# A change to a kernel

A Trainium2 kernel in Tile for eight cores. Each change is traced through the code before it is run; then its result is given, and at the end why.

## The inputs

From the reference program:

~~~python
D_MODEL = 1024
BATCH = 1
SEQ = 256
DEPTH = 1
RET_HEADS = 8
RET_DK = 64
RET_DV = 128
RET_CHUNK = 128
DIFF_HEADS = 8
DIFF_DK = 64
DIFF_DV = 2 * DIFF_DK
Q_BLOCK = 128
EPS = 1e-6
RET_QK = RET_HEADS * RET_DK
RET_V = RET_HEADS * RET_DV
DIFF_QK = DIFF_HEADS * 2 * DIFF_DK
DIFF_V = DIFF_HEADS * DIFF_DV
IN_SPLITS = (RET_QK, RET_QK, RET_V, RET_V, DIFF_QK, DIFF_QK, DIFF_V, DIFF_V, D_MODEL, D_MODEL)
N_IN = 2 * RET_QK + 2 * RET_V + 2 * DIFF_QK + 2 * DIFF_V + 2 * D_MODEL
DEPTH_2 = 2
N_A = DEPTH_2 // 2
N_B = DEPTH_2 - N_A
N_HEADS = 16
HEAD_DIM = D_MODEL // N_HEADS
D_FF = 2816
CONV_WIDTH = 31
RMS_EPS = 1e-6
LN_EPS = 1e-5
HALF_STEP = 0.5
_drawn_inputs = setup_float32
def setup_float32(seed=0):
    out = dict(first_inputs(seed))
    for name, value in second_inputs(seed + 1).items():
        if name != "x":
            out[name + "_2"] = value
    return out
def setup_float32(seed=0):
    import zlib
    import numpy as np
    out = dict(_drawn_inputs(seed))
    spreads = {}
    factors = {'ret_norm_g': 8.0,
     'diff_q_norm_g': 8.0,
     'diff_k_norm_g': 8.0,
     'diff_lq1': 200.0,
     'diff_lk1': 46.352,
     'diff_lq2': 8.0,
     'diff_lk2': 8.0,
     'diff_sub_norm_g': 8.0,
     'ffn1_norm_2': 5.305,
     'mix_norm_2': 4.666,
     'ffn2_norm_2': 6.256,
     'conv_b_pw1_2': 32.222,
     'conv_b_dw_2': 22.959,
     'conv_ln_g_2': 19.764,
     'conv_ln_b_2': 39.9,
     'conv_b_pw2_2': 28.198,
     'kv_norm_2': 18.5,
     'final_norm_2': 25.778}
    for name, (base, spread) in spreads.items():
        noise = np.random.default_rng([zlib.crc32(name.encode()), seed]).standard_normal(out[name].shape)
        drawn = base * np.exp(spread * noise) if base else spread * noise
        out[name] = __import__('jax').numpy.asarray(drawn.astype(out[name].dtype))
    for name, factor in factors.items():
        out[name] = (out[name] * factor).astype(out[name].dtype)
    return out
def setup_inputs():
    return {k: jnp.asarray(v).astype(jnp.bfloat16) for k, v in setup_float32(0).items()}
~~~

## The kernel

This version passes the check below.

~~~python
import math
import ml_dtypes
import numpy as np
import concourse.bass as bass
from concourse import mybir
ALL = ("core_a", "core_b", "hbm")
BF = mybir.dt.bfloat16
F16 = mybir.dt.float16
F32 = mybir.dt.float32
OP = mybir.AluOpType
AF = mybir.ActivationFunctionType
AX = mybir.AxisListType
GROUPS = [list(range(8))]
def input_shard_spec():
    return {
        "ret_norm_g": (None, ALL),
        "diff_sub_norm_g": (None, ALL),
        "ret_w_o": (None, None, ALL),
        "diff_w_o": (None, None, ALL),
        "w_out": (None, ALL, None),
        "ffn1_w_gate_2": (None, None, ALL),
        "ffn1_w_up_2": (None, None, ALL),
        "ffn1_w_down_2": (None, ALL, None),
        "ffn2_w_gate_2": (None, None, ALL),
        "ffn2_w_up_2": (None, None, ALL),
        "ffn2_w_down_2": (None, ALL, None),
        "conv_w_dw_2": (None, None, ALL),
        "conv_b_dw_2": (None, ALL),
        "conv_ln_g_2": (None, ALL),
        "conv_ln_b_2": (None, ALL),
        "conv_w_pw2_2": (None, ALL, None),
        "attn_w_q_2": (None, None, ALL),
        "attn_w_o_2": (None, ALL, None),
    }
def _tables():
    p = np.arange(128)
    ident = np.eye(128)
    rev = np.eye(128)[::-1]
    maskr = np.where(127 - p[None, :] >= p[:, None], -1e30, 0.0)
    sel = (p[:, None] % 16 == np.arange(16)[None, :]).astype(np.float64)
    sel2 = (p[:, None] // 8 == np.arange(16)[None, :]).astype(np.float64)
    consts = np.concatenate([ident, rev, maskr, sel, sel2], 1).astype(ml_dtypes.bfloat16)
    rtab = np.zeros((8, 128, 256), np.float16)
    btab = np.zeros((8, 128, 256), ml_dtypes.bfloat16)
    for h in range(8):
        lg = math.log1p(-(2.0 ** (-5.0 - h)))
        d = (p[None, :] - p[:, None]).astype(np.float64)
        rtab[h, :, 0:128] = np.exp((d + 128) * lg) * 0.125
        rtab[h, :, 128:256] = np.where(d >= 0, np.exp(np.maximum(d, 0) * lg), 0.0) * 0.125
        slope = 2.0 ** (-(h + 1))
        e = (p[:, None] - p[None, :]).astype(np.float64)
        btab[h, :, 0:128] = (-slope * (e + 128)).astype(ml_dtypes.bfloat16)
        btab[h, :, 128:256] = np.where(e >= 0, -slope * e, -1e30).astype(ml_dtypes.bfloat16)
    return consts, rtab, btab
R_RET, R_SUB, R_LQ, R_LK = range(4)
NE = 4
R_F1, R_MIX, R_F2, R_KV, R_FIN, R_BP2, R_BDW, R_LNG, R_LNB, R_BA, R_BG = (
    0, 16, 32, 48, 56, 64, 72, 73, 74, 75, 76)
NV = 77
def kernel(tc, ins, outs):
    nc = tc.nc
    out = outs[0]
    V, S, T, G = nc.vector, nc.scalar, nc.tensor, nc.gpsimd
    consts_np, rtab_np, btab_np = _tables()
    d_const = nc.inline_tensor(consts_np, name="ktab_const")
    d_rtab = nc.inline_tensor(rtab_np, name="ktab_ret")
    d_btab = nc.inline_tensor(btab_np, name="ktab_bias")
    with (
        tc.sbuf_pool(name="wp", bufs=1) as wp,
        tc.sbuf_pool(name="overlay", bufs=1) as ov,
        tc.sbuf_pool(name="work", bufs=2) as sp,
        tc.psum_pool(name="ps", bufs=1) as pp,
    ):
        def W(shape, dt, name):
            return wp.tile(shape, dt, name=name)
        ov_next = [0, 0]
        def O(shape, dt, name, late=0):
            size = int(np.prod(shape[1:])) * mybir.dt.size(dt)
            off = ov_next[late]
            ov_next[late] = off + (size + 31) // 32 * 32
            return ov.tile(shape, dt, name=name, offset=off)
        def psA(shape, dt=F32):
            return pp.tile(shape, dt, name="psA", tag="A", bufs=3)
        def psB(shape, dt=F32):
            return pp.tile(shape, dt, name="psB", tag="B", bufs=2)
        def psC(shape, dt=F32):
            return pp.tile(shape, dt, name="psC", tag="C", bufs=2)
        cst = W([128, 416], BF, "cst")
        nc.scalar.dma_start(out=cst[:], in_=d_const[:, :])
        vecn = W([8, 128], BF, "vecn")
        nc.scalar.dma_start(out=vecn[:], in_=ins["norm_g"][0].rearrange("(k p) -> k p", p=128))
        xt = O([128, 2, 1024], BF, "xt")
        for t in range(2):
            nc.sync.dma_start(out=xt[:, t, :], in_=ins["x"][0, 128 * t:128 * t + 128, :])
        pid = nc.sync.partition_id()
        vecq = W([2, 128], BF, "vecq")
        vece = W([NE, 128], BF, "vece")
        vec = W([NV, 128], BF, "vec")
        def vrow(tile_, r, n, src, eng=nc.gpsimd, cols=slice(0, 128)):
            eng.dma_start(out=tile_[r:r + n, cols], in_=src)
        for off in (0, 64):
            c_ = slice(off, off + 64)
            vrow(vecq, 0, 1, ins["diff_q_norm_g"][:, :], nc.scalar, cols=c_)
            vrow(vecq, 1, 1, ins["diff_k_norm_g"][:, :], nc.scalar, cols=c_)
            vrow(vece, R_LQ, 1, ins["diff_lq2" if off else "diff_lq1"][:, :], cols=c_)
            vrow(vece, R_LK, 1, ins["diff_lk2" if off else "diff_lk1"][:, :], cols=c_)
        vrow(vece, R_RET, 1, ins["ret_norm_g"][:, :])
        vrow(vece, R_SUB, 1, ins["diff_sub_norm_g"][:, :])
        vecd = W([31, 128], BF, "vecd")
        vrow(vecd, 0, 31, ins["conv_w_dw_2"][0])
        vrow(vec, R_F1, 16, ins["ffn1_norm_2"][:, :].rearrange("l (k p) -> (l k) p", p=128))
        vrow(vec, R_MIX, 16, ins["mix_norm_2"][:, :].rearrange("l (k p) -> (l k) p", p=128))
        vrow(vec, R_F2, 16, ins["ffn2_norm_2"][:, :].rearrange("l (k p) -> (l k) p", p=128))
        vrow(vec, R_KV, 8, ins["kv_norm_2"][:].rearrange("(k p) -> k p", p=128))
        vrow(vec, R_FIN, 8, ins["final_norm_2"][:].rearrange("(k p) -> k p", p=128))
        vrow(vec, R_BP2, 8, ins["conv_b_pw2_2"][0].rearrange("(k p) -> k p", p=128))
        vrow(vec, R_BDW, 1, ins["conv_b_dw_2"][:, :])
        vrow(vec, R_LNG, 1, ins["conv_ln_g_2"][:, :])
        vrow(vec, R_LNB, 1, ins["conv_ln_b_2"][:, :])
        w_in = ins["w_in"]
        def wcols(tile_ap, src, off, n, mul=128):
            nc.sync.dma_start(
                out=tile_ap,
                in_=src[:, bass.ds(pid * mul + off, n)].rearrange("(k p) c -> p k c", p=128),
            )
        w_qk_r = O([128, 8, 128], BF, "w_qk_r")
        w_qkd = O([128, 8, 256], BF, "w_qkd")
        w_v = O([128, 8, 256], BF, "w_v")
        w_gt = O([128, 8, 256], BF, "w_gt")
        w_mg = O([128, 8, 256], BF, "w_mg")
        wcols(w_qkd[:, :, 0:128], w_in[0], 3072, 128)
        wcols(w_qkd[:, :, 128:256], w_in[0], 4096, 128)
        wcols(w_qk_r[:, :, 0:64], w_in[0], 0, 64, 64)
        wcols(w_qk_r[:, :, 64:128], w_in[0], 512, 64, 64)
        wcols(w_v[:, :, 0:128], w_in[0], 1024, 128)
        wcols(w_v[:, :, 128:256], w_in[0], 5120, 128)
        rtab = W([128, 256], F16, "rtab")
        btab = W([128, 256], BF, "btab")
        nc.sync.dma_start(out=btab[:], in_=d_btab[bass.ds(pid, 1), :, :].rearrange("a p c -> p (a c)"))
        nc.sync.dma_start(out=rtab[:], in_=d_rtab[bass.ds(pid, 1), :, :].rearrange("a p c -> p (a c)"))
        xo = W([32, 1024], BF, "xo")
        for t in range(2):
            nc.sync.dma_start(out=xo[16 * t:16 * t + 16, :], in_=ins["x"][0, bass.ds(pid * 16 + 128 * t, 16), :])
        wcols(w_gt[:, :, 0:128], w_in[0], 2048, 128)
        wcols(w_gt[:, :, 128:256], w_in[0], 6144, 128)
        wcols(w_mg[:, :, 0:128], w_in[0], 7168, 128)
        wcols(w_mg[:, :, 128:256], w_in[0], 8192, 128)
        w_ro = O([128, 8, 128], BF, "w_ro")
        w_do = O([128, 8, 128], BF, "w_do")
        nc.sync.dma_start(out=w_ro[:], in_=ins["ret_w_o"][0].rearrange("(k p) c -> p k c", p=128))
        nc.sync.dma_start(out=w_do[:], in_=ins["diff_w_o"][0].rearrange("(k p) c -> p k c", p=128))
        w_out = W([128, 1024], BF, "w_out")
        nc.sync.dma_start(out=w_out[:], in_=ins["w_out"][0])
        vrow(vec, R_BA, 1, ins["conv_b_pw1_2"][:, bass.ds(pid * 128, 128)], nc.sync)
        vrow(vec, R_BG, 1, ins["conv_b_pw1_2"][:, bass.ds(pid * 128 + 1024, 128)], nc.sync)
        pending = []
        def later(dst, src):
            pending.append((dst, src))
        def release(after=None):
            if pending:
                dst, src = pending.pop(0)
                ld = nc.sync.dma_start(out=dst, in_=src)
                if after is not None:
                    tc.add_manual_dep(
                        ld.ins,
                        after.ins.name,
                        mybir.DependencyInfo(mybir.DependencyClass.Sync, mybir.DependencyReason.DATA),
                        reason="load in a gap between exchanges",
                    )
        def load_ffn(nm, i):
            mk = (lambda *a: O(*a, late=1)) if i else W
            wg = mk([128, 8, 352], BF, f"wg_{nm}{i}")
            wu = mk([128, 8, 352], BF, f"wu_{nm}{i}")
            wd = mk([128, 3, 1024], BF, f"wd_{nm}{i}")
            for w_, src in ((wg, ins[f"{nm}_w_gate_2"]), (wu, ins[f"{nm}_w_up_2"])):
                for k in range(2):
                    later(w_[:, 4 * k:4 * k + 4, :], src[i, 512 * k:512 * k + 512, :].rearrange("(k p) c -> p k c", p=128))
            for k in range(2):
                later(wd[:, k, :], ins[f"{nm}_w_down_2"][i, 128 * k:128 * k + 128, :])
            later(wd[0:96, 2, :], ins[f"{nm}_w_down_2"][i, 256:352, :])
            return wg, wu, wd
        def latercols(dst, src, off, n):
            for k in range(2):
                rows = slice(512 * k, 512 * k + 512)
                sl_ = src[rows, :] if off is None else src[rows, bass.ds(pid * n + off, n)]
                later(dst[:, 4 * k:4 * k + 4, :], sl_.rearrange("(k p) c -> p k c", p=128))
        wf = {}
        wf["ffn1", 0] = load_ffn("ffn1", 0)
        w_pa = W([128, 8, 128], BF, "w_pa")
        w_pg = W([128, 8, 128], BF, "w_pg")
        latercols(w_pa, ins["conv_w_pw1_2"][0], 0, 128)
        latercols(w_pg, ins["conv_w_pw1_2"][0], 1024, 128)
        w_p2 = W([128, 1024], BF, "w_p2")
        later(w_p2[:], ins["conv_w_pw2_2"][0])
        while pending:
            release()
        wf["ffn2", 0] = load_ffn("ffn2", 0)
        w_k = W([128, 8, 128], BF, "w_k")
        w_vv = W([128, 8, 128], BF, "w_vv")
        w_q = W([128, 8, 128], BF, "w_q")
        w_ao = W([128, 1024], BF, "w_ao")
        identb = cst[:, 0:128]
        rev = cst[:, 128:256]
        maskr = cst[:, 256:384]
        sel = cst[:, 384:400]
        sel2 = cst[:, 400:416]
        nc.scalar.preload_act_table_set("natural_log_exp_and_others")
        onesb = W([128, 128], BF, "onesb")
        V.memset(onesb[:], 1.0)
        ident16 = W([128, 128], F16, "ident16")
        rev16 = W([128, 128], F16, "rev16")
        ident32 = W([128, 128], F32, "ident32")
        V.tensor_copy(ident32[:], identb)
        V.tensor_copy(ident16[:], identb)
        V.tensor_copy(rev16[:], rev)
        ones32 = W([128, 128], F32, "ones32")
        zeros = W([128, 256], F32, "zeros")
        V.memset(ones32[:], 1.0)
        V.memset(zeros[:], 0.0)
        dps = pp.tile([128, 4, 128], F32, name="dps", tag="D", bufs=1)
        def warm(n, rhs=None):
            if rhs is None:
                rhs = onesb[:].unsqueeze(1).to_broadcast([128, 4, 128])
            for _ in range(n):
                T.matmul(dps[:, 0:rhs.shape[1]] if len(rhs.shape) == 3 else dps[:].rearrange("p a b -> p (a b)")[:, 0:rhs.shape[1]], lhsT=onesb[:], rhs=rhs, start=True, stop=True)
        warm(7)
        gn = W([128, 8], F32, "gn")
        vc0 = W([128, NE], F32, "vc0")
        vc = W([128, NV], F32, "vc")
        def vcol(dst, src, n):
            vps = psC([128, 128], BF)
            T.transpose(vps[:, 0:n], src[0:n, :], identb[0:n, 0:n])
            V.tensor_copy(dst[:], vps[:, 0:n])
        vcol(gn, vecn, 8)
        gq = W([128, 2], F32, "gq")
        vcol(gq, vecq, 2)
        gk8 = W([128, 1], F32, "gk8")
        V.tensor_scalar(gk8[:], gq[:, 1:2], 8.0, None, op0=OP.mult)
        def col(r, n=1):
            return vc[:, r:r + n]
        I32 = mybir.dt.int32
        def rsqrt_steps(v, shape, tag):
            y = sp.tile(shape, F32, name="rsy" + tag)
            h = sp.tile(shape, F32, name="rsh" + tag)
            a = sp.tile(shape, F32, name="rsa" + tag)
            V.tensor_scalar(a[:].bitcast(I32), v.bitcast(I32), 1, None, op0=OP.logical_shift_right)
            V.tensor_scalar(h[:], v, -0.5, None, op0=OP.mult)
            yield
            V.tensor_scalar(y[:].bitcast(I32), a[:].bitcast(I32), -1.0, float(0x5F3759DF), op0=OP.mult, op1=OP.add)
            yield
            for it in range(2):
                if shape[1] == 1:
                    V.scalar_tensor_tensor(a[:], y[:], h[:], y[:], op0=OP.mult, op1=OP.mult)
                else:
                    V.tensor_tensor(a[:], y[:], y[:], op=OP.mult)
                    yield
                    V.tensor_tensor(a[:], a[:], h[:], op=OP.mult)
                yield
                V.scalar_tensor_tensor(y[:] if it == 0 else v, a[:], 1.5, y[:], op0=OP.add, op1=OP.mult)
                yield
        def rsqrt_act(v):
            S.activation(v, v, AF.Ln)
            S.activation(v, v, AF.Exp, scale=-0.5)
        def rsqrt_(v, shape, tag):
            for _ in rsqrt_steps(v, shape, tag):
                pass
        ss = W([128, 2], F32, "ss")
        junk = O([128, 1024], BF, "junk")
        hi = O([128, 8, 256], F16, "hi")
        lo = O([128, 8, 256], F16, "lo")
        for c4 in range(2):
            xp = psA([128, 4, 256], BF)
            for c in range(4):
                for t in range(2):
                    T.transpose(xp[:, c, 128 * t:128 * t + 128], xt[:, t, 128 * (4 * c4 + c):128 * (4 * c4 + c) + 128], identb)
            for c in range(4):
                k = 4 * c4 + c
                hi_last = S.activation(hi[:, k, :], xp[:, c, :], AF.Copy, scale=gn[:, k:k + 1])
                V.scalar_tensor_tensor(lo[:, k, :], xp[:, c, :], gn[:, k:k + 1], hi[:, k, :], op0=OP.mult, op1=OP.subtract)
        for t in range(2):
            sq_ = S.activation(junk[:], xt[:, t, :], AF.Square, accum_out=ss[:, t:t + 1])
            tc.add_manual_dep(
                sq_.ins,
                hi_last.ins.name,
                mybir.DependencyInfo(mybir.DependencyClass.NoSync, mybir.DependencyReason.DATA),
                reason="squares behind the transposed copies",
            )
        var1 = W([128, 2], F32, "var1")
        V.tensor_scalar(var1[:], ss[:], 1.0 / 1024, 1e-6, op0=OP.mult, op1=OP.add)
        rtok = W([128, 2], F32, "rtok")
        V.tensor_copy(rtok[:], var1[:])
        rsqrt_act(rtok[:])
        epsv = W([128, 2], F32, "epsv")
        V.tensor_scalar(epsv[:], var1[:], 64e-6, None, op0=OP.mult)
        dg = W([128, 2, 128], F32, "dg")
        for t in range(2):
            V.tensor_scalar(dg[:, t, :], identb, rtok[:, t:t + 1], None, op0=OP.mult)
        ssb = psC([128, 256])
        T.matmul(ssb[:], lhsT=ones32[:], rhs=dg[:].rearrange("p t c -> p (t c)"), start=True, stop=True)
        rstd1 = W([128, 256], F32, "rstd1")
        V.tensor_copy(rstd1[:], ssb[:])
        xres = [W([128, 8, 16], F32, f"xres{t}") for t in range(2)]
        xop = psC([128, 8, 32], BF)
        for c in range(8):
            T.transpose(xop[:, c, :], xo[:, 128 * c:128 * c + 128], identb[0:32, 0:32])
        for t in range(2):
            V.tensor_copy(xres[t][:], xop[:, :, 16 * t:16 * t + 16])
        vcol(vc0, vece, NE)
        lp = W([128, 4], F32, "lp")
        V.memset(lp[:], 0.0)
        V.tensor_mul(lp[0:64, 0:1], vc0[0:64, R_LQ:R_LQ + 1], vc0[0:64, R_LK:R_LK + 1])
        V.tensor_mul(lp[64:128, 1:2], vc0[64:128, R_LQ:R_LQ + 1], vc0[64:128, R_LK:R_LK + 1])
        lps = psC([128, 2])
        T.matmul(lps[:], lhsT=ones32[:], rhs=lp[:, 0:2], start=True, stop=True)
        S.activation(lp[:, 2:4], lps[:], AF.Exp)
        lam = W([128, 1], F32, "lam")
        V.scalar_tensor_tensor(lam[:], lp[:, 2:3], 0.2, lp[:, 3:4], op0=OP.add, op1=OP.subtract)
        gcol = W([128, 8], F32, "gcol")
        V.tensor_scalar(gcol[:, 0:1], vc0[:, R_RET:R_RET + 1], math.sqrt(128.0), None, op0=OP.mult)
        V.tensor_scalar(gcol[:, 1:2], vc0[:, R_SUB:R_SUB + 1], 0.8 * math.sqrt(128.0), None, op0=OP.mult)
        vcd = W([128, 31], F32, "vcd")
        vcol(vcd, vecd, 31)
        diag = W([128, 31, 128], BF, "diag")
        def proj(ps, w, cols, rhs_list):
            n = len(rhs_list) * 8
            i = 0
            for rhs in rhs_list:
                for c in range(8):
                    T.matmul(ps, lhsT=w[:, c, cols], rhs=rhs[:, c, :], start=(i == 0), stop=(i == n - 1))
                    i += 1
        full = slice(0, 128)
        qkh = W([128, 2, 256], F16, "qkh")
        qkl = W([128, 2, 256], F16, "qkl")
        zqk, rq = [], []
        pzs = [psB([128, 256]) for _ in range(2)]
        for c in range(8):
            for src in (hi, lo):
                for t in range(2):
                    T.matmul(pzs[t][:], lhsT=src[:, c, 128 * t:128 * t + 128], rhs=w_qkd[:, c, :], start=(c == 0 and src is hi), stop=(c == 7 and src is lo))
        pr = psA([128, 256])
        proj(pr[:], w_qk_r, full, [hi])
        qr = W([64, 256], F16, "qr")
        kr = W([64, 256], F16, "kr")
        V.tensor_tensor(qr[:], pr[0:64, :], rstd1[0:64, :], op=OP.mult)
        V.tensor_tensor(kr[:], pr[64:128, :], rstd1[64:128, :], op=OP.mult)
        vv = W([128, 2, 256], F16, "vv")
        for t in range(2):
            pv = psA([128, 256])
            for c in range(8):
                T.matmul(pv[:], lhsT=hi[:, c, 128 * t:128 * t + 128], rhs=w_v[:, c, :], start=(c == 0), stop=(c == 7))
            S.activation(vv[:, t, :], pv[:], AF.Copy, scale=rtok[:, t:t + 1])
        for t in range(2):
            pz = pzs[t]
            sq = sp.tile([128, 4, 64], F32, name="sq")
            S.activation(sq[:].rearrange("p a b -> p (a b)"), pz[:], AF.Square)
            rr = sp.tile([128, 4], F32, name="rr")
            V.tensor_reduce(rr[:], sq[:], axis=AX.X, op=OP.add)
            V.tensor_scalar(rr[:], rr[:], epsv[:, t:t + 1], None, op0=OP.add)
            rsqrt_act(rr[:])
            zn = sp.tile([128, 4, 64], F32, name="zn")
            V.tensor_tensor(zn[:], pz[:].rearrange("p (a b) -> p a b", b=64), rr[:].unsqueeze(2).to_broadcast([128, 4, 64]), op=OP.mult)
            pzt = psA([128, 2, 128])
            for j in range(2):
                T.transpose(pzt[:, j, :], zn[:, 2 * j:2 * j + 2, :].rearrange("p a b -> p (a b)"), ident32[:])
            cols = slice(128 * t, 128 * t + 128)
            for j, g_ in enumerate((gq[:, 0:1], gk8[:])):
                S.activation(qkh[:, j, cols], pzt[:, j, :], AF.Copy, scale=g_)
                V.scalar_tensor_tensor(qkl[:, j, cols], pzt[:, j, :], g_, qkh[:, j, cols], op0=OP.mult, op1=OP.subtract)
        def scores1(t):
            kw = 128 * (t + 1)
            q0 = 128 * t
            pe = sp.tile([128, 2, 256], F16, name="pe")
            sums = sp.tile([128, 2], F32, name="sums")
            nm = sp.tile([128, 2], F32, name="nm")
            for j in range(2):
                rows = slice(64 * j, 64 * j + 64)
                s_ = psB([128, 256])
                T.matmul(s_[:, 0:kw], lhsT=identb, rhs=btab[:, 256 - kw:256], start=True, stop=False)
                for n_, (a_, b_) in enumerate(((qkh, qkh), (qkl, qkh), (qkh, qkl))):
                    T.matmul(s_[:, 0:kw], lhsT=a_[rows, 0, q0:q0 + 128], rhs=b_[rows, 1, 0:kw], start=False, stop=(n_ == 2))
                V.tensor_reduce(nm[:, j:j + 1], s_[:, 0:kw], axis=AX.X, op=OP.max, negate=True)
                S.activation(pe[:, j, 0:kw], s_[:, 0:kw], AF.Exp, bias=nm[:, j:j + 1], accum_out=sums[:, j:j + 1])
            rc = sp.tile([128, 2], F32, name="rc")
            V.reciprocal(rc[:], sums[:])
            V.tensor_tensor(rc[:, 1:2], rc[:, 1:2], lam[:], op=OP.mult)
            t2 = sp.tile([128, 256], F32, name="t2")
            V.tensor_scalar(t2[:, 0:kw], pe[:, 1, 0:kw], rc[:, 1:2], None, op0=OP.mult)
            aa = sp.tile([128, 256], F16, name="aa")
            V.scalar_tensor_tensor(aa[:, 0:kw], pe[:, 0, 0:kw], rc[:, 0:1], t2[:, 0:kw], op0=OP.mult, op1=OP.subtract)
            aT = sp.tile([128, 2, 128], F16, name="aT")
            pt = psC([128, 2, 128], F16)
            for b in range(t + 1):
                T.transpose(pt[:, b, :], aa[:, 128 * b:128 * b + 128], ident16[:])
            V.tensor_copy(aT[:, 0:t + 1, :], pt[:, 0:t + 1, :])
            sc = sp.tile([128, 2, 128], F16, name="sc")
            psc = psB([128, 2, 128])
            for b in range(t + 1):
                T.matmul(psc[:, b, :], lhsT=kr[:, 128 * b:128 * b + 128], rhs=qr[:, q0:q0 + 128], start=True, stop=True)
            V.tensor_tensor(sc[:, 0:t + 1, :], psc[:, 0:t + 1, :], rtab[:, 256 - kw:256].rearrange("p (b n) -> p b n", n=128), op=OP.mult)
            return aT, sc
        sat = [scores1(t) for t in range(2)]
        sg = W([128, 2, 256], F32, "sg")
        mgz = W([128, 2, 256], F32, "mgz")
        gg = W([128, 2, 256], F32, "gg")
        for j in range(2):
            pg = psA([128, 256])
            proj(pg[:], w_gt, slice(128 * j, 128 * j + 128), [hi])
            V.tensor_tensor(gg[:, j, :], pg[:], rstd1[:], op=OP.mult)
        V.tensor_scalar(sg[:], gg[:], -80.0, None, op0=OP.max)
        S.activation(sg[:], sg[:], AF.Exp, scale=-1.0)
        S.activation(sg[:], sg[:], AF.Ln, bias=1.0)
        S.activation(sg[:], sg[:], AF.Exp, scale=-1.0)
        V.tensor_tensor(sg[:], sg[:], gg[:], op=OP.mult)
        last_exp = []
        def values1(t, aT, sc):
            q0 = 128 * t
            po = psA([128, 2, 128])
            for b in range(t + 1):
                T.matmul(po[:, 0, :], lhsT=vv[:, b, 0:128], rhs=sc[:, b, :], start=(b == 0), stop=(b == t))
            for b in range(t + 1):
                T.matmul(po[:, 1, :], lhsT=vv[:, b, 128:256], rhs=aT[:, b, :], start=(b == 0), stop=(b == t))
            o2 = sp.tile([128, 2, 128], BF, name="o2")
            S.activation(o2[:], po[:], AF.Square)
            pn = psC([128, 2, 128])
            T.matmul(pn[:].rearrange("p a b -> p (a b)"), lhsT=onesb[:], rhs=o2[:].rearrange("p a b -> p (a b)"), start=True, stop=True)
            rn = sp.tile([128, 2, 128], F32, name="rn")
            V.tensor_scalar(rn[:], pn[:], 128e-6, None, op0=OP.add)
            S.activation(rn[:], rn[:], AF.Ln)
            last_exp.append(S.activation(rn[:], rn[:], AF.Exp, scale=-0.5))
            V.tensor_tensor(rn[:], rn[:], sg[:, :, q0:q0 + 128], op=OP.mult)
            o16 = sp.tile([128, 2, 128], F16, name="o16")
            for j in range(2):
                V.scalar_tensor_tensor(o16[:, j, :], po[:, j, :], gcol[:, j:j + 1], rn[:, j, :], op0=OP.mult, op1=OP.mult)
            return o16
        o16s = [values1(t, *sat[t]) for t in range(2)]
        for j in range(2):
            pg = psA([128, 256])
            proj(pg[:], w_mg, slice(128 * j, 128 * j + 128), [hi])
            V.tensor_tensor(mgz[:, j, :], pg[:], rstd1[:], op=OP.mult)
        vcol(vc, vec, NV)
        V.tensor_scalar(gcol[:, 3:4], col(R_BG), 0.5, None, op0=OP.mult)
        shared = []
        def X(shape, dt, name):
            t = W(shape, dt, name)
            shared.append(t)
            return t
        ago = [X([128, 8, 256], F16, f"ago{t}") for t in range(2)]
        NK = 7
        rsb2 = [[[X([128, 512], F16, f"rsb{i}_{t}_{h}") for h in range(2)] for t in range(2)] for i in range(2)]
        agb2 = [[X([128, 8, 128], F16, f"agb{i}_{t}") for t in range(2)] for i in range(2)]
        rst2 = [[X([128, 8, 16], F32, f"rst{i}_{t}") for t in range(2)] for i in range(2)]
        rsb = [rsb2[i % 2] for i in range(NK)]
        agb = [agb2[i % 2] for i in range(NK)]
        rst = [rst2[i % 2] for i in range(NK)]
        agk = [X([128, 8, 128], F16, f"agk{t}") for t in range(2)]
        lnb = [X([128, 8, 2], F32, f"lnb{t}") for t in range(2)]
        nsem = 2 + 4 * 2 * NK + 2 + 2
        with tc.collective(replica_groups=GROUPS, shared_outs=[s[:] for s in shared], sems=nsem) as cc:
            sem_i = [0]
            def xchg(dst, src, **pat):
                s = cc.sems[sem_i[0]]
                sem_i[0] += 1
                inc = cc.remote_dma_broadcast_einops(dst[:], src, remote_sem=s, **pat)
                cc.wait_inc(s, inc, acquire=[dst[:]])
            for t in range(2):
                xchg(ago[t], o16s[t][:].rearrange("p a b -> p (a b)"), repeat="R p f -> S p R f")
            ld = nc.scalar.preload_act_table_set("silu_and_others")
            for e_ in last_exp:
                tc.add_manual_dep(
                    ld.ins,
                    e_.ins.name,
                    mybir.DependencyInfo(mybir.DependencyClass.Sync, mybir.DependencyReason.DATA),
                    reason="table set after the last exp",
                )
            th_ = S.activation(mgz[:], mgz[:], AF.Tanh, scale=0.5)
            tc.add_manual_dep(
                th_.ins,
                ld.ins.name,
                mybir.DependencyInfo(mybir.DependencyClass.Sync, mybir.DependencyReason.DATA),
                reason="behind its table set",
            )
            def reduce_steps(i, t, scale, gains, bias=False):
                sm = psC([128, 9, 16])
                s2 = sp.tile([128, 8, 16], BF, name="s2")
                xgs = [sp.tile([128, 8, 16], F16, name=f"xg{j}") for j in range(len(gains))]
                last = i == 6
                def gained(j, hs):
                    gr = gains[j][0]
                    n_ = hs.stop - hs.start
                    dst = xgs[j][:, hs, :]
                    if last:
                        dst = xgs[j][:].rearrange("p a b -> p (a b)").rearrange("p (b a) -> p a b", a=8)
                    V.tensor_tensor(dst, xres[t][:, hs, :], vc[:, gr + hs.start:gr + hs.stop].unsqueeze(2).to_broadcast([128, n_, 16]), op=OP.mult)
                if bias:
                    V.tensor_tensor(xres[t][:], xres[t][:], col(R_BP2, 8).unsqueeze(2).to_broadcast([128, 8, 16]), op=OP.add)
                for c in range(8):
                    rb = rsb[i][t][c // 4]
                    T.matmul(sm[:, c, :], lhsT=rb[:, 128 * (c % 4):128 * (c % 4) + 128], rhs=sel, start=True, stop=True)
                r_ = V.scalar_tensor_tensor(xres[t][:], sm[:, 0:8, :], scale, xres[t][:], op0=OP.mult, op1=OP.add)
                gained(0, slice(0, 8))
                S.activation(s2[:], xres[t][:], AF.Square)
                xchg(gains[0][1], xgs[0][:].rearrange("p a b -> p (a b)"), repeat="R p f -> S p R f")
                release(r_)
                yield
                for c in range(8):
                    T.matmul(sm[:, 8, :], lhsT=onesb[:], rhs=s2[:, c, :], start=(c == 0), stop=(c == 7))
                yield
                rv = sp.tile([128, 16], F32, name="rv")
                V.tensor_scalar(rv[:], sm[:, 8, :], 1.0 / 1024, 1e-6, op0=OP.mult, op1=OP.add)
                yield
                yield from rsqrt_steps(rv[:], [128, 16], "k")
                xchg(rst[i][t], rv[:], repeat="R p f -> S p R f")
                yield
                for j in range(1, len(gains)):
                    gained(j, slice(0, 8))
                    xchg(gains[j][1], xgs[j][:].rearrange("p a b -> p (a b)"), repeat="R p f -> S p R f")
                yield
            def down_steps(i, t, lhs_list):
                n = len(lhs_list)
                pds = [psB([128, 512]) for _ in range(2)]
                for j, (lh, rw) in enumerate(lhs_list):
                    for hh in range(2):
                        T.matmul(pds[hh][:], lhsT=lh, rhs=rw[:, 512 * hh:512 * hh + 512], start=(j == 0), stop=(j == n - 1))
                yield
                for hh in range(2):
                    part = sp.tile([128, 512], F16, name=f"part{hh}")
                    S.activation(part[:, 0:288], pds[hh][:, 0:288], AF.Copy)
                    e_ = V.tensor_copy(part[:, 288:512], pds[hh][:, 288:512])
                    xchg(rsb[i][t][hh], part[:], rearrange="R (S p) f -> S (R p) f")
                    if hh == 1:
                        release(e_)
                    yield
            def chunk(ag, c):
                return ag[:, :, 16 * c:16 * c + 16]
            def rstd(i, t):
                return rst[i][t][:].rearrange("p a b -> p (a b)")
            def rstd2(i, t, p=128):
                return rst[i][t][0:p].rearrange("p a b -> p (a b)").unsqueeze(1).to_broadcast([p, 2, 128])
            def ffn_steps(nm, li, i, t, ag):
                wg, wu, wd = wf[nm, li]
                hid = sp.tile([128, 3, 128], F16, name="hid")
                pgs, gus = {}, {}
                mws = (128, 128, 96)
                def mm(m, part=range(16)):
                    mw = mws[m]
                    if 0 in part:
                        pgs[m] = psA([128, 2, 128])
                    pg = pgs[m]
                    for j, w in enumerate((wg, wu)):
                        for c in range(8):
                            if 8 * j + c not in part:
                                continue
                            T.matmul(pg[0:mw, j, :], lhsT=w[:, c, 128 * m:128 * m + mw], rhs=chunk(ag, c), start=(c == 0), stop=(c == 7))
                def act(m):
                    mw = mws[m]
                    gu = gus[m] = sp.tile([128, 2, 128], F32, name="gu")
                    V.tensor_tensor(gu[0:mw], pgs[m][0:mw], rstd2(i - 1, t, mw), op=OP.mult)
                    sl = gus[m, "s"] = sp.tile([128, 128], F32, name="sl")
                    S.activation(sl[0:mw, :], gu[0:mw, 0, :], AF.Silu)
                def hidden(m):
                    mw = mws[m]
                    V.tensor_tensor(hid[0:mw, m, :], gus[m, "s"][0:mw, :], gus[m][0:mw, 1, :], op=OP.mult)
                mm(0)
                yield
                mm(1)
                yield
                act(0)
                act(1)
                yield
                mm(2, range(12))
                yield
                mm(2, range(12, 16))
                yield
                hidden(0)
                yield
                hidden(1)
                yield
                act(2)
                yield
                hidden(2)
                yield
                yield from down_steps(i, t, [(hid[0:mws[m], m, :], wd[0:mws[m], m, :]) for m in range(3)])
            FFN_MERGE = (0, 0, 1, 1, 0, 0, 1, 3, 6)
            def block1b_steps(t):
                q0 = 128 * t
                py = psA([128, 2, 128])
                for j, w in enumerate((w_ro, w_do)):
                    for c in range(8):
                        T.matmul(py[:, j, :], lhsT=w[:, c, :], rhs=ago[t][:, c, 128 * j:128 * j + 128], start=(c == 0), stop=(c == 7))
                mm = sp.tile([128, 2, 128], F32, name="mm")
                V.scalar_tensor_tensor(mm[:], mgz[:, :, q0:q0 + 128], 1.0, py[:], op0=OP.add, op1=OP.mult)
                m16 = sp.tile([128, 128], F16, name="m16")
                V.tensor_tensor(m16[:], mm[:, 0, :], mm[:, 1, :], op=OP.add)
                yield
                yield from down_steps(0, t, [(m16[:], w_out)])
            glu = W([128, 286], F16, "glu")
            V.memset(glu[:, 0:30], 0.0)
            cvs = {}
            def conv1_steps(t):
                ag = agb[1][t]
                pg = psA([128, 2, 128])
                for j, w in enumerate((w_pg, w_pa)):
                    for c in range(8):
                        T.matmul(pg[:, j, :], lhsT=w[:, c, :], rhs=chunk(ag, c), start=(c == 0), stop=(c == 7))
                yield
                gb = sp.tile([128, 2, 128], F32, name="gu")
                V.tensor_tensor(gb[:], pg[:], rstd2(1, t), op=OP.mult)
                th = sp.tile([128, 128], F32, name="th")
                S.activation(th[:], gb[:, 0, :], AF.Tanh, bias=gcol[:, 3:4], scale=0.5)
                ab = sp.tile([128, 128], F32, name="ab")
                V.tensor_scalar(ab[:], gb[:, 1, :], col(R_BA), None, op0=OP.add)
                yield
                V.scalar_tensor_tensor(glu[:, 30 + 128 * t:158 + 128 * t], th[:], 1.0, ab[:], op0=OP.add, op1=OP.mult)
                yield
                pc = psA([128, 128])
                for j in range(31):
                    T.matmul(pc[:], lhsT=diag[:, j, :], rhs=glu[:, 128 * t + j:128 * t + j + 128], start=(j == 0), stop=(j == 30))
                    if j in (8, 20):
                        yield
                yield
                cs = cvs[t] = sp.tile([128, 2, 128], F32, name="cs")
                V.tensor_scalar(cs[:, 0, :], pc[:], col(R_BDW), None, op0=OP.add)
                S.activation(cs[:, 1, :], pc[:], AF.Square, bias=col(R_BDW))
                pst = psC([128, 2])
                for j in range(2):
                    T.matmul(pst[:, j:j + 1], lhsT=cs[:, j, :], rhs=ones32[:, 0:1], start=True, stop=True)
                row = sp.tile([128, 2], F32, name="row")
                release(V.tensor_copy(row[:], pst[:]))
                xchg(lnb[t], row[:], repeat="R p f -> S p R f")
                yield
            CONV1_MERGE = (0, 1, 1, 4, 6)
            def conv2_steps(t):
                cs = cvs[t]
                ms = sp.tile([128, 2], F32, name="ms")
                V.tensor_reduce(ms[:], lnb[t][:].rearrange("p r j -> p j r"), axis=AX.X, op=OP.add)
                release(V.tensor_scalar(ms[:], ms[:], 1.0 / 1024, None, op0=OP.mult))
                ab2 = sp.tile([128, 2], F32, name="ab2")
                V.tensor_tensor(ab2[:, 1:2], ms[:, 0:1], ms[:, 0:1], op=OP.mult)
                V.scalar_tensor_tensor(ab2[:, 0:1], ms[:, 1:2], 1e-5, ab2[:, 1:2], op0=OP.add, op1=OP.subtract)
                yield
                for _ in rsqrt_steps(ab2[:, 0:1], [128, 1], "l"):
                    pass
                dl = sp.tile([128, 2, 128], F32, name="dl")
                pb = psC([128, 2, 128])
                V.scalar_tensor_tensor(ab2[:, 1:2], ms[:, 0:1], -1.0, ab2[:, 0:1], op0=OP.mult, op1=OP.mult)
                for j in range(2):
                    V.tensor_scalar(dl[:, j, :], ident32[:], ab2[:, j:j + 1], None, op0=OP.mult)
                yield
                for j in range(2):
                    T.matmul(pb[:, j, :], lhsT=ones32[:], rhs=dl[:, j, :], start=True, stop=True)
                dd = sp.tile([128, 128], F32, name="dd")
                V.tensor_tensor(dd[:], pb[:, 0, :], cs[:, 0, :], op=OP.mult)
                V.tensor_tensor(dd[:], pb[:, 1, :], dd[:], op=OP.add)
                ac = sp.tile([128, 128], F16, name="ac")
                S.activation(ac[:], dd[:], AF.Silu, bias=col(R_LNB), scale=col(R_LNG))
                yield
                yield from down_steps(2, t, [(ac[:], w_p2)])
            krev = W([128, 2, 128], F16, "krev")
            vrev = W([128, 2, 128], F16, "vrev")
            def kv_steps(t):
                ag = agk[t]
                pk = psA([128, 2, 128])
                for j, w in enumerate((w_k, w_vv)):
                    for c in range(8):
                        T.matmul(pk[:, j, :], lhsT=w[:, c, :], rhs=chunk(ag, c), start=(c == 0), stop=(c == 7))
                yield
                kv = sp.tile([128, 2, 128], F16, name="kv")
                V.tensor_tensor(kv[:], pk[:], rstd2(3, t), op=OP.mult)
                yield
                pt = psA([128, 2, 128], F16)
                for j in range(2):
                    T.transpose(pt[:, j, :], kv[:, j, :], ident16[:])
                kvt = sp.tile([128, 2, 128], F16, name="kvt")
                V.tensor_copy(kvt[:], pt[:])
                yield
                pr = psA([128, 2, 128])
                T.matmul(pr[:, 0, :], lhsT=kvt[:, 0, :], rhs=rev16[:], start=True, stop=True)
                T.matmul(pr[:, 1, :], lhsT=rev16[:], rhs=kvt[:, 1, :], start=True, stop=True)
                S.activation(krev[:, t, :], pr[:, 0, :], AF.Copy)
                S.activation(vrev[:, t, :], pr[:, 1, :], AF.Copy)
                yield
            def attn_steps(t):
                nb = t + 1
                nk = 128 * nb
                ag = agb[4][t]
                pq_ = psA([128, 128])
                for c in range(8):
                    T.matmul(pq_[:], lhsT=w_q[:, c, :], rhs=chunk(ag, c), start=(c == 0), stop=(c == 7))
                yield
                q16 = sp.tile([128, 128], F16, name="q16")
                V.scalar_tensor_tensor(q16[:], pq_[:], 0.125, rstd(4, t), op0=OP.mult, op1=OP.mult)
                zs = [psB([128, nk]) for _ in range(2)]
                th = sp.tile([128, 2, 256], F32, name="zth")
                cp = sp.tile([128, 2, 257], F32, name="zcp")
                wt = sp.tile([128, 2, 256], F16, name="zwt")
                V.memset(cp[:, :, 0:1], 1.0)
                for h in range(2):
                    rows = slice(64 * h, 64 * h + 64)
                    z = zs[h]
                    for b in range(nb):
                        T.matmul(z[:, 128 * b:128 * b + 128], lhsT=q16[rows, :], rhs=krev[rows, t - b, :], start=True, stop=(b > 0))
                        if b == 0:
                            T.matmul(z[:, 0:128], lhsT=identb, rhs=maskr, start=False, stop=True)
                    S.activation(th[:, h, 0:nk], z[:], AF.Tanh, scale=0.5)
                yield
                pw = psA([128, 2, 2, 128], F16)
                wT = sp.tile([128, 2, 2, 128], F16, name="zwT")
                V.tensor_scalar(th[:, :, 0:nk], th[:, :, 0:nk], -0.5, 0.5, op0=OP.mult, op1=OP.add)
                for h in range(2):
                    V.tensor_tensor_scan(cp[:, h, 1:nk + 1], th[:, h, 0:nk], zeros[:, 0:nk], 1.0, op0=OP.mult, op1=OP.add)
                yield
                for h in range(2):
                    V.tensor_tensor(wt[:, h, 0:nk], cp[:, h, 0:nk], cp[:, h, 1:nk + 1], op=OP.subtract)
                    for b in range(nb):
                        T.transpose(pw[:, h, b, :], wt[:, h, 128 * b:128 * b + 128], ident16[:])
                S.activation(wT[:, :, 0:nb, :], pw[:, :, 0:nb, :], AF.Copy)
                yield
                po = psB([128, 128])
                for h in range(2):
                    rows = slice(64 * h, 64 * h + 64)
                    for b in range(nb):
                        T.matmul(po[rows, :], lhsT=vrev[:, t - b, rows], rhs=wT[:, h, b, :], start=(b == 0), stop=(b == t))
                ao = sp.tile([128, 128], F16, name="ao")
                release(V.tensor_copy(ao[:], po[:]))
                yield
                yield from down_steps(5, t, [(ao[:], w_ao)])
            def final_steps(t):
                ots = [sp.tile([128, 4, 128], BF, name=f"ot{j}") for j in range(2)]
                pts = [psA([128, 4, 128], F16) for _ in range(2)]
                for r in range(8):
                    T.transpose(pts[r // 4][:, r % 4, :], agb[6][t][:, r, :], ident16[:])
                yield
                rt = sp.tile([128, 8, 16], F32, name="rt")
                V.tensor_tensor(rt[:], rst[6][t][:], sel2.unsqueeze(1).to_broadcast([128, 8, 16]), op=OP.mult)
                rf = sp.tile([128, 8], F32, name="rf")
                V.tensor_reduce(rf[:], rt[:], axis=AX.X, op=OP.add)
                yield
                for j in range(2):
                    if t == 1 and j == 1:
                        V.tensor_tensor(ots[j][:], pts[j][:], rf[:, 4:8].unsqueeze(2).to_broadcast([128, 4, 128]), op=OP.mult)
                    else:
                        for r in range(4):
                            S.activation(ots[j][:, r, :], pts[j][:, r, :], AF.Copy, scale=rf[:, 4 * j + r:4 * j + r + 1])
                    nc.sync.dma_start(
                        out=out[0, 128 * t + 64 * j:128 * t + 64 * j + 64, :].rearrange("(r s) (c p) -> (s c) r p", s=16, c=8),
                        in_=ots[j][:],
                    )
                yield
            def steps(g, n=1000):
                for _ in range(n):
                    if g is None or next(g, "end") == "end":
                        return
            def merge(f, r, pattern):
                for n_ in pattern:
                    steps(f, 1)
                    steps(r, n_)
                steps(f)
                steps(r)
            def chain(*gs):
                for g in gs:
                    yield from g
            stage = {
                0: (0.5, lambda t: [(R_F1, agb[0][t])]),
                1: (0.5, lambda t: [(R_MIX, agb[1][t])]),
                2: (1.0, lambda t: [(R_F2, agb[2][t])]),
                3: (0.5, lambda t: [(R_F1 + 8, agb[3][t]), (R_KV, agk[t])]),
                4: (0.5, lambda t: [(R_MIX + 8, agb[4][t])]),
                5: (1.0, lambda t: [(R_F2 + 8, agb[5][t])]),
                6: (0.5, lambda t: [(R_FIN, agb[6][t])]),
            }
            def red(i, t):
                sc_, g_ = stage[i]
                return reduce_steps(i, t, sc_, g_(t), bias=(i == 2))
            ENG = {mybir.EngineType.PE, mybir.EngineType.DVE, mybir.EngineType.Activation, mybir.EngineType.Pool, mybir.EngineType.SP}
            with tc.manual_schedule(engines=ENG):
                warm(12, o16s[0][:])
                for j in range(31):
                    V.tensor_scalar(diag[:, j, :], identb, vcd[:, j:j + 1], 0.5, op0=OP.mult, op1=OP.mult)
                steps(block1b_steps(0))
                wf["ffn1", 1] = load_ffn("ffn1", 1)
                merge(block1b_steps(1), red(0, 0), (1, 1, 0, 0))
                latercols(w_k, ins["w_kv_2"], 0, 128)
                latercols(w_vv, ins["w_kv_2"], 1024, 128)
                latercols(w_q, ins["attn_w_q_2"][0], None, 128)
                later(w_ao[:], ins["attn_w_o_2"][0])
                wf["ffn2", 1] = load_ffn("ffn2", 1)
                merge(ffn_steps("ffn1", 0, 1, 0, agb[0][0]), red(0, 1), FFN_MERGE)
                merge(ffn_steps("ffn1", 0, 1, 1, agb[0][1]), red(1, 0), FFN_MERGE)
                c0, c1, l0, rd = conv1_steps(0), conv1_steps(1), conv2_steps(0), red(1, 1)
                steps(c0, 2)
                warm(2)
                steps(rd, 1)
                steps(c0, 1)
                warm(3)
                steps(c0, 1)
                steps(rd)
                steps(c0, 2)
                steps(c1, 1)
                steps(c0, 1)
                warm(2)
                steps(c1, 2)
                steps(l0, 1)
                steps(c1, 1)
                steps(l0, 1)
                steps(c1, 1)
                steps(l0, 1)
                steps(c1, 1)
                steps(l0, 1)
                steps(c1, 1)
                steps(l0)
                cv, rd, ff = conv2_steps(1), red(2, 0), ffn_steps("ffn2", 0, 3, 0, agb[2][0])
                warm(4)
                steps(cv, 1)
                steps(rd, 1)
                warm(2)
                steps(cv, 1)
                steps(rd, 1)
                warm(3)
                steps(cv, 1)
                steps(rd)
                steps(ff, 1)
                steps(cv, 1)
                steps(ff, 1)
                steps(cv)
                merge(ff, red(2, 1), (0, 0, 1, 0, 2, 3, 12))
                merge(ffn_steps("ffn2", 0, 3, 1, agb[2][1]), red(3, 0), FFN_MERGE)
                merge(ffn_steps("ffn1", 1, 4, 0, agb[3][0]), red(3, 1), FFN_MERGE)
                ff, rd, kv = ffn_steps("ffn1", 1, 4, 1, agb[3][1]), red(4, 0), kv_steps(0)
                steps(ff, 3)
                steps(rd, 1)
                steps(ff, 1)
                steps(rd, 1)
                steps(ff, 1)
                steps(kv, 1)
                steps(ff, 2)
                steps(rd, 1)
                steps(ff, 1)
                steps(rd, 3)
                steps(ff, 1)
                steps(rd)
                steps(kv, 1)
                steps(ff, 1)
                steps(kv, 1)
                steps(ff)
                steps(kv)
                a, rd, kv = attn_steps(0), red(4, 1), kv_steps(1)
                steps(a, 2)
                steps(rd, 1)
                steps(kv, 1)
                steps(a, 1)
                steps(rd, 1)
                warm(3)
                steps(a, 1)
                steps(kv, 1)
                steps(rd, 3)
                steps(kv, 1)
                warm(1)
                steps(a, 1)
                steps(rd)
                steps(kv)
                warm(1)
                steps(a)
                a, rd, ff = attn_steps(1), red(5, 0), ffn_steps("ffn2", 1, 6, 0, agb[5][0])
                steps(a, 1)
                warm(2)
                steps(a, 1)
                steps(rd, 1)
                warm(4)
                steps(a, 1)
                steps(rd, 1)
                steps(a, 1)
                steps(rd, 4)
                steps(ff, 1)
                steps(a, 1)
                steps(rd)
                steps(ff, 1)
                steps(a)
                merge(ff, red(5, 1), (0, 0, 1, 0, 2, 3, 6))
                merge(ffn_steps("ffn2", 1, 6, 1, agb[5][1]), red(6, 0), FFN_MERGE)
                while pending:
                    release()
                merge(red(6, 1), final_steps(0), (1, 0, 1, 1))
                steps(final_steps(1))
~~~

## The check

Each version is built for the chip and then run in the instruction-level simulator with its race detector on. The run must end, and the outputs must be finite and agree with the reference within bounds. A version can fail by a data race, a semaphore race, a deadlock, NaN or inf, wrong values, a read of memory that it has not written, or a refusal by the build. The simulator fills memory that was never written with NaN and refuses most reads of bytes that still belong to an earlier tile. Tile gives a tile its slot at its first write; tiles of one tag take their slots in the order in which the code first writes them, while other ready work may be reordered; a deadlock over slots is found when the kernel is built.

## Change 1, to the kernel above

~~~diff
--- before.py
+++ after.py
@@ -507,8 +507,7 @@
                 yield
                 rv = sp.tile([128, 16], F32, name="rv")
                 V.tensor_scalar(rv[:], sm[:, 8, :], 1.0 / 1024, 1e-6, op0=OP.mult, op1=OP.add)
-                yield
-                yield from rsqrt_steps(rv[:], [128, 16], "k")
+                nc.gpsimd.tensor_scalar(rv[:], rv[:], -0.5, None, op0=OP.pow)
                 xchg(rst[i][t], rv[:], repeat="R p f -> S p R f")
                 yield
                 for j in range(1, len(gains)):
~~~

### Trace

1. One hunk, in `reduce_steps`. It removes one bare `yield` and `yield from rsqrt_steps(rv[:], [128, 16], "k")`, and adds `nc.gpsimd.tensor_scalar(rv[:], rv[:], -0.5, None, op0=OP.pow)`. It touches SBUF tile `rv` ([128,16] fp32, two slots). Tags `rsyk`, `rshk` and `rsak` vanish. The step count of every `red(i, t)` changes. No exchange or semaphore line changes.

2. Operand legality. `rv` is written by `V.tensor_scalar(rv[:], sm[:, 8, :], 1.0 / 1024, 1e-6, ...)`, so the PSUM operand stays on the Vector engine. The new instruction reads and writes SBUF only. The Trainium skill's PSUM page bars GpSimd from PSUM, and that bar is not met here. Shape and dtype agree, and -0.5 is an immediate. Whether GpSimd accepts `pow` is something the Trainium skill does not say; no printed line refuses it. This remains open.

3. Value. Is `pow` the same function? The removed code takes the shift, subtracts from 0x5F3759DF, and runs y·(1.5 + h·y²) twice with h = -0.5v, writing the last result to `v`. That is v^-0.5 approximately. The new line gives v^-0.5 directly. The base is a mean of squares plus 1e-6, hence positive, so neither a negative base nor a zero arises. The result lands in `rv`, the name the exchange sends.

4. Ordering around the new write. The chain is Vector write, GpSimd read and write in place, then `xchg(rst[i][t], rv[:], ...)` reading. All three name the tile `rv`, and Tile derives both waits. Each GpSimd core reads and writes the same partitions, so the in-place form crosses no core. The neighbouring `s2` and `xg0` are not touched by it.

5. Step counts. Formerly the yields were 1 (exchange of xg0), 2 (s2 matmuls), 3 (rv), eight from the root, then 12 and 13. The root gives 1+1+2·3 = 8, since shape[1] is 16. Now there are four. `steps` stops when `next(g, "end")` returns "end", so surplus calls do nothing.

6. Does a consumer now precede its producer? With `FFN_MERGE = (0,0,1,1,0,0,1,3,6)`, red step 1 still follows ffn step 3, step 2 follows step 4, and step 3 follows step 7. Step 3 now includes the root and the rst exchange; step 4 follows ffn step 8. The first three starts do not move, so `rsb` reads are where they were. All that moves is earlier. In the conv phase, `steps(rd)` still drains before c1 reads rst[1][1]. In the attn(1) phase `steps(rd, 4)` precedes `steps(ff, 1)`, which reads agb[5][0], sent in red step 1.

7. Does earlier issue overwrite `rst2`? Buffers alternate by i % 2. Tightest is rst[5] over rst[3], because `kv_steps` reads rst[3] late. red(5,0) is issued after kv_steps(0) and kv_steps(1) both end. Across cores, red(5,0) first consumes rsb[5][0] from every core, which comes from attn(0), which needs krev[0], produced after rst[3][0] was read. For t=1, rsb[5][1] needs krev[1], after rst[3][1]. For rst[6] over rst[4], each core's attn reads `rstd(4, t)` before its partials 5 and hence 6. That closes the remote overwrite.

8. Slots. `sm` (tag C, two banks) is last read by the `rv` line, still step 3, so it is held no longer. `rv` is now allocated and sent in one step. `xg1` exists only for i=3 and is sent one step later; two slots serve t=0 and t=1. The second sends of red(3,0) and red(3,1) fall before their merges end. No tile is held longer.

9. Queue order and semaphores. `sem_i` increments in emission order, identical on all cores; the total stays 2 + 4·2·7 + 2 + 2 = 62. If exchanges are issued on the Pool queue, `pow` waits for a Vector result that depends only on the xg0-independent matmuls and on rsb already received. No later Pool instruction is needed for it, so no cycle forms.

10. Final merge, pattern (1,0,1,1): red(6,1) takes its four steps with final(0) between them. final(0) reads rst[6][0] from the finished red(6,0), and final(1) follows completion of red(6,1).

11. Weighing. Ordering, overwrite, slots and value all close. The riskiest new access is the in-place GpSimd write of `rv` before `xchg(rst[i][t], rv[:], ...)`, closed by Tile's tracking of that tile. The residual risk is a build refusal of `pow` on that engine. The forecast is a pass.

Verdict before the run: it passes the check (chance of passing: 80 in 100).

### Result

The version was refused by the build.

~~~text
AssertionError: tensor_scalar on nc.gpsimd: op0=pow and op1=bypass must each be one of bypass, add, subtract, mult, max, min, is_equal, is_gt, is_ge, is_le, is_lt, the Pool engine's TENSOR_SCALAR op set (neuron-cc: NCC_IXCG966 "Instruction engine check failed (Pool)"; a bit-vector op pair is a Vector-engine-only form there, NCC_IBIR766). not_equal and the bit-vector ops run on nc.vector.tensor_scalar; divide, pow, mod and abs_max on neither engine's tensor_scalar
~~~

## Why change 1 failed

Another version passed the same check. Against the failing version:

~~~diff
--- before.py
+++ after.py
@@ -216,6 +216,8 @@
         ones32 = W([128, 128], F32, "ones32")
         zeros = W([128, 256], F32, "zeros")
         V.memset(ones32[:], 1.0)
+        mhalf = W([128, 16], F32, "mhalf")
+        V.memset(mhalf[:], -0.5)
         V.memset(zeros[:], 0.0)
         dps = pp.tile([128, 4, 128], F32, name="dps", tag="D", bufs=1)
         def warm(n, rhs=None):
@@ -507,7 +509,7 @@
                 yield
                 rv = sp.tile([128, 16], F32, name="rv")
                 V.tensor_scalar(rv[:], sm[:, 8, :], 1.0 / 1024, 1e-6, op0=OP.mult, op1=OP.add)
-                nc.gpsimd.tensor_scalar(rv[:], rv[:], -0.5, None, op0=OP.pow)
+                nc.gpsimd.tensor_tensor(rv[:], rv[:], mhalf[:], op=OP.pow)
                 xchg(rst[i][t], rv[:], repeat="R p f -> S p R f")
                 yield
                 for j in range(1, len(gains)):
~~~

The added line `nc.gpsimd.tensor_scalar(rv[:], rv[:], -0.5, None, op0=OP.pow)` is refused while the kernel is built. The message gives the rule: each op of a Pool `tensor_scalar` must be one of bypass, add, subtract, mult, max, min and five comparisons. Here `op0` is `pow`, which is outside that set; the `None` second scalar appears as `op1=bypass`, which is inside it. So `pow` alone breaks the rule. The message adds that `pow` runs on neither engine's `tensor_scalar`, so the Vector form would be refused too. The line stands in `reduce_steps`, so the first reduction traced meets it, whatever the schedule.

The repair writes a constant tile, `V.memset(mhalf[:], -0.5)`, and changes the instruction to `nc.gpsimd.tensor_tensor(rv[:], rv[:], mhalf[:], op=OP.pow)`. Both inputs are [128, 16] fp32 in SBUF. It computes the same power through another instruction that the build accepts, so it cures the fault and does not hide it. That `tensor_tensor` on Pool takes `pow` is shown by the passing run.

The kernel before change 1 had no `pow`: its `rsqrt_steps` used shift, multiply and add on the Vector engine.

On a chip. The build refuses this version, so no program exists and nothing reaches a chip.

The trace in hindsight. Step 2 stopped short of the fault; the forecast in step 11 is false. Step 2 wrote that "Whether GpSimd accepts `pow` is something the Trainium skill does not say; no printed line refuses it", left that open, and step 11 still forecast a pass. The absence of a refusing line was taken as weak evidence of legality. The printed code gave a warning: all its `tensor_scalar` lines use mult, add, max and a logical shift on `V`, none uses `pow`, and the inverse root is built from a bit trick or from `AF.Ln` and `AF.Exp`. That makes `pow` a new op on a new engine; the message gives the exact set.

Step 9 counts correctly: 2 + 4·2·7 + 2 + 2 is 62, the size of `nsem`, and it is also the number of exchanges emitted. By the code, each reduction stage and half sends two partials, one gained tile and one `rst`, so 56 for seven stages; with two `ago`, two `lnb` and two `agk` the 62 does agree. The total holds, though the step did not derive it. Steps 3 to 8 and 10 concern a program that was never built; this result tests none of them.

To carry over. When a change moves arithmetic to another engine or instruction, check the ALU op against that instruction's op set on that engine: by the message, `pow` is outside `tensor_scalar` on both Pool and Vector, while Pool's `tensor_tensor` with `pow` built and passed here.
